# A change to a kernel

A Trainium2 kernel in raw Bass. Each change is traced through the code before it is run; then its result is given, and at the end why.

## The inputs

From the reference program:

~~~python
D_MODEL = 1024
BATCH = 1
SEQ = 256
DEPTH = 1
HEAD_DIM = 64
SB_HEADS = 8
MB_HEADS = 8
SB_WIDTH = SB_HEADS * HEAD_DIM
MB_WIDTH = MB_HEADS * HEAD_DIM
SB_QBLOCK = 128
MB_BLOCK = 256
MB_TOPK = 3
MB_QCHUNK = 64
REL_BUCKETS = 32
REL_MAX_DIST = 128
IN_WIDTH = 3 * SB_WIDTH + 3 * MB_WIDTH + 2 * D_MODEL
N_EXPERTS = 64
N_GROUPS = 8
TOPK_GROUPS = 4
TOPK_EXPERTS = 8
EXPERT_FF = 256
SHARED_FF = 256
ROUTED_SCALE = 2.5
MOE_ROW_BLOCK = 256
N_MOD = 6
EPS = 1e-6
NEG = -1e30
D_CONV = D_MODEL
CONV_WIDTH = 3
MLA_HEADS = 8
QK_NOPE = 128
QK_ROPE = 64
V_HEAD = 128
Q_LORA = 256
KV_LORA = 128
ROPE_THETA = 10000.0
Q_BLOCK = 128
MEM_LEN = 256
MEM_HEADS = 4
MEM_HEAD_DIM = D_MODEL // MEM_HEADS
N_EXPERTS_2 = 16
EXPERT_FF_2 = 1024
CAPACITY_FACTOR = 2
IN_COLS = 3 * D_CONV + Q_LORA + KV_LORA + QK_ROPE + 2 * D_MODEL
_drawn_inputs = setup_inputs
def setup_inputs(seed=0):
    out = dict(first_inputs(seed))
    for name, value in second_inputs(seed + 1).items():
        if name != "x":
            out[name + "_2"] = value
    return out
def setup_inputs(seed=0):
    import zlib
    import numpy as np
    out = dict(_drawn_inputs(seed))
    spreads = {}
    factors = {'norm_mix_g_2': 2.917,
     'conv_b_2': 4.249,
     'q_norm_g_2': 8.0,
     'kv_norm_g_2': 8.0,
     'b_gate_2': 8.0,
     'norm_mem_g_2': 8.0,
     'norm_memkv_g_2': 8.0,
     'norm_moe_g_2': 10.209,
     'norm_final_g_2': 8.031}
    for name, (base, spread) in spreads.items():
        noise = np.random.default_rng([zlib.crc32(name.encode()), seed]).standard_normal(out[name].shape)
        drawn = base * np.exp(spread * noise) if base else spread * noise
        out[name] = __import__('jax').numpy.asarray(drawn.astype(out[name].dtype))
    for name, factor in factors.items():
        out[name] = (out[name] * factor).astype(out[name].dtype)
    return out
~~~

## The kernel

This version passes the check below. Parts that the changes do not touch are left out, as marked.

~~~python
import math
from contextlib import ExitStack
import numpy as np
import concourse.bass as bass
from concourse import mybir
F32 = mybir.dt.float32
F32R = mybir.dt.float32r
I32 = mybir.dt.int32
ALU = mybir.AluOpType
ACT = mybir.ActivationFunctionType
AX = mybir.AxisListType.X
P = 128
D = 1024
KT = D // P
T = 256
# ... lines 16 to 25 left out
PLANNED = 68
EXTRA = T * TOPK // 32
# ... lines 28 to 32 left out
PIECE_AT = {_p: _u for _u, _p in enumerate((10, 11, 13, 14, 16, 17, 19, 20))}
# ... lines 34 to 44 left out
RING, SLOT = 6, 4096
# ... lines 46 to 50 left out
for _name, _rows in (("c", 8), ("b_ada", 48), ("norm1_g", 8), ("norm2_g", 8), ("final_g", 8), ("norm_mix_g_2", 8),
                     ("norm_mem_g_2", 8), ("norm_memkv_g_2", 8), ("norm_moe_g_2", 8), ("norm_final_g_2", 8)):
    VEC[_name] = (sum(n for _, n in VEC.values()), _rows)
VEC2 = {}
for _name, _rows in (("b_gate_2", 16), ("conv_w_2", 24), ("conv_b_2", 8), ("q_norm_g_2", 2), ("kv_norm_g_2", 1),
                     ("rel_bias", 8)):
    VEC2[_name] = (sum(n for _, n in VEC2.values()), _rows)
VEC2_AT = sum(n for _, n in VEC.values())
VEC_WIDTH = VEC2_AT + sum(n for _, n in VEC2.values())
# ... lines 60 to 68 left out
    before = (r[:, None] < r[None, :]).astype(np.float32)
# ... lines 70 to 77 left out
    half = MLA_ROPE // 2
# ... lines 79 to 105 left out
    large = 16 + (np.log(nf / np.float32(16)) / np.float32(math.log(8.0)) * np.float32(16)).astype(np.int32)
    bucket = np.where(n < 16, n, np.minimum(large, 31))
    onehot = (np.arange(32)[:, None] == bucket[None, :]).astype(np.float32)
    return {"cst": cst, "rope": rope, "buckets": onehot, "order": order}
ADA_FIRST, ADA = 4, 12
# ... lines 111 to 117 stand in the diff
    CHUNKS_A += [("w_ada", 512 * _j, 512, 8) for _j in ADA_BEHIND.get(_c, ())]
CHUNKS_A += [("w_branch_sb", 0, 1024, 4), ("w_branch_mb", 0, 1024, 4), ("w_out", 0, 512, 8), ("w_out", 512, 512, 8),
             ("w_ada", 512 * (ADA - 2), 512, 8), ("w_ada", 512 * (ADA - 1), 512, 8), ("shared_gate", 0, 0, 0)]
CHUNKS_B = [("w_in_2", 3072, 512, 8), ("w_in_2", 0, 512, 8), ("w_in_2", 512, 512, 8), ("w_uq_2", 0, 1536, 2), ("w_ukv_2", 0, 2048, 1)]
CHUNKS_B += [("w_in_2", _c, 512, 8) for _c in (1024, 1536, 2048, 2560, 3520, 4032, 4544, 5056)]
CHUNKS_B += [(_w, _c, 512, 8) for _w in ("w_conv_out_2", "w_mla_out_2", "w_mix_out_2", "w_mem_q_2", "w_mem_out_2")
             for _c in (0, 512)]
WHOLE = ("w_ada", "shared_gate", "w_uq_2", "w_ukv_2")
# ... lines 126 to 131 left out
SLOT_A, NA = slots_of(CHUNKS_A, 0)
SLOT_B, NAB = slots_of(CHUNKS_B, NA)
NB = NAB - NA
NU = NA - 1
# ... lines 136 to 144 stand in the diff
JOBS += ["brs_0", f"av{PAIRS - 1}", "brs_1", "brm_0", "brm_1", "brs_2", "brm_2", "brs_3", "brm_3"]
JOBS += ["out0", "out1", "out2", "ms2", "out3", "ada10", "ada11", "logit1"]
JOBS += ["hN0", "route1", "hN1", "hN2", "hN3", "gate2", "shg", "rank1", "count1", "tabT", "start1", "itemR", "itemW", "eidx"]
JOBS += ["cq", "ckv", "ms34", "sum34"] + [f"xc{j}" for j in range(2)] + ["msq"] + [f"xc{j}" for j in range(2, 4)]
JOBS += [f"qn{j}" for j in range(4)] + [f"qr{j}" for j in range(2)] + [f"kn{j}" for j in range(4)] + \
        [f"v{j}" for j in range(4)] + [f"rot{j}" for j in range(3)]
JOBS += ["fill0"]
for _p in range(HEADS // 2):
    _a, _b, _f = 2 * _p, 2 * _p + 1, 4 * _p
    JOBS += [f"ls{_a}", f"ls{_b}"] + [f"fill{_f + _n}" for _n in ((0, 1) if _p else (1, 2))]
    JOBS += [f"lp{_a}"] + ([f"fill{_f + 2}"] if _p else []) + [f"lp{_b}"] + ([] if _p else [f"fill{_f + 3}"]) + [f"lo{_a}"]
    JOBS += ([f"fill{_f + 3}"] if _p else []) + [f"lo{_b}"]
JOBS += [f"conv{j}" for j in range(4)] + [f"mla{j}" for j in range(4)] + ["mix0", "mix1", "mix2", "mix3"]
JOBS += ["mq0", "ms5", "mq1", "row5", "mq2", "mS0", "mS1", "mq3", "mP0", "mP1", "mS2", "mS3", "mO0", "mO1"]
JOBS += ["mP2", "mo0", "mP3", "mO2", "mo1", "mO3", "mo2", "mo3"]
JOBS += ["ms6", "logit2", "gN0", "row6", "route2", "gN1", "gN2", "gN3"]
JOBS += ["affT", "selT", "rank2"]
# ... lines 162 to 166 left out
for _name in JOBS + JOBS2:
    if _name in PLACED:
        AT[_name] = (PLACED[_name], sum(b == PLACED[_name] for b, _ in AT.values()))
        continue
    while (_name == "logit1" and _next % BANKS != 6) or (_name == "cq" and _next % BANKS != 4) or (_name == "ms7" and _next % BANKS <= 3):
        _next += 1
    AT[_name] = (_next % BANKS, sum(b == _next % BANKS for b, _ in AT.values()))
    _next += 1
assert len(AT) == len(JOBS) + len(JOBS2)
def last_uses(names):
    return list({AT[n][0]: n for n in names}.values())
def build(nc, a, out):
    ctx = ExitStack()
    with ctx:
        def sb(name, shape, dt=F32):
            return ctx.enter_context(nc.sbuf_tensor(name, shape, dt))
        def sem(name):
            return ctx.enter_context(nc.semaphore(name))
        ring_place = nc.sbuf_base
        sb("ring_place", [P, RING * SLOT + 8])
        ring_place += -ring_place % 32
        ring = nc.alloc_sbuf_tensor_at("ring", [P, RING, SLOT], F32, offset=ring_place)
        ring_r = nc.alloc_sbuf_tensor_at("ring_r", [P, RING, SLOT], F32R, offset=ring_place)
        NBUF, BUF = 13, KT * T
        sb("arena_place", [P, NBUF * BUF])
        place = nc.sbuf_base - NBUF * BUF * 4
        arena = nc.alloc_sbuf_tensor_at("arena", [P, NBUF * BUF], F32, offset=place)
        arena_r = nc.alloc_sbuf_tensor_at("arena_r", [P, NBUF * BUF], F32R, offset=place)
# ... lines 195 to 199 left out
        added_place = sb("added_place", [P, SLOT])
        tab_i = sb("item_table", [1, ITEMS], I32)
        psum = ctx.enter_context(nc.psum_tensor("psum", [P, 8, 512], F32))
        bias_table = nc.dram_tensor("bias_table", (HEADS, ROWS_BIAS, PAD), F32, kind="Internal").ap()
        def buf(i, n=BUF, off=0):
            return arena[:, i * BUF + off:i * BUF + off + n]
# ... lines 206 to 210 left out
        before = cst[:, C_BEFORE:C_BEFORE + P]
        after = cst[:, C_AFTER:C_AFTER + P]
# ... lines 213 to 218 left out
        merged = tiles(8)
        memK, memV = tiles(11), buf(12).rearrange("p (t f) -> p t f", t=TT)
        memN, memM = memK, tiles(1)
        sq, sq_g, sq_mem = [tiles(8), tiles(9)], tiles(7), tiles(12)
# ... lines 223 to 228 stand in the diff
        late_rows = [buf(9, 512, 0), buf(9, 512, 512)]
        onehot = buf(6, T, 768)
        bias_st = buf(2, PAD)[0:HEADS, :]
        biasT = buf(10).rearrange("p (h c) -> p h c", h=HEADS)
# ... lines 233 to 269 left out
        down_sh = added_place[:, BUF:SLOT].rearrange("p (k c) -> p k c", k=2)
# ... lines 271 to 305 left out
        PARTS = {"h1": (tiles_r(0), tiles_r(1)), "O": (tiles_r(2), tiles_r(7)),
# ... lines 307 to 309 left out
        WHOLE_X = {"h1": hT, "merged": merged, "h4": hT, "conv": gbT, "mla": oT, "yn": yn, "h5": hT}
        PART_AT = {x: i for i, x in enumerate(PARTS)}
# ... lines 312 to 322 left out
        order_in = sem("order_constants_arrived")
        wr1_in, rope_in, wr2_in = sem("router1_arrived"), sem("rope_arrived"), sem("router2_arrived")
        rbias_in = sem("router_bias_arrived")
        out_done = sem("output_written")
# ... lines 327 to 333 stand in the diff
        bank_full = [sem(f"bank{i}_full") for i in range(BANKS + 1)]
        bank_free = [sem(f"bank{i}_free") for i in range(BANKS + 1)]
        squares_ready, mean_ready, rstd_ready, normed = (sem(n) for n in ("squares_ready", "mean_ready", "rstd_ready", "normed"))
        dve_step, act_step = sem("dve_step"), sem("act_step")
        csil_ready, cs32_ready, mod_full, mod_ready = (
            sem(n) for n in ("c_silu_ready", "c_silu_wide_ready", "mod_columns_full", "mod_ready"))
# ... lines 340 to 346 left out
        w_high, w_low = sem("weights_high_ready"), sem("weights_low_ready")
        x_high, x_low = sem("activation_high_ready"), sem("activation_low_ready")
# ... lines 349 to 372 left out
        def bank(name):
            return psum[:, AT[name][0], :]
        def full(eng, name):
            eng.wait_ge(bank_full[AT[name][0]], AT[name][1] + 1)
            return bank(name)
# ... lines 378 to 381 left out
        def where(chunk_id):
            part, n = chunk_id
            chunks, at, base, loads = (CHUNKS_A, SLOT_A, 0, load_a) if part == "a" else (CHUNKS_B, SLOT_B, NA, load_b)
            s = at[n] % RING
            return s, loads[s], 16 * sum(pieces(chunks[m]) for m in range(n + 1) if at[m] % RING == s)
        def pieces(spec):
            return 2 if spec[:3] == ("w_in_2", 3072, 512) else 1
        added = [buf(11, SLOT), buf(9, SLOT)]
        ORDER2 = (0, 1, "first added", "second added", 2, 3, 4, 5)
        once = buf(5, SLOT)
# ... lines 392 to 395 left out
        def slot2(c, first):
# ... lines 397 to 407 left out
            s = (NA + NB + j) % RING
            return ring[:, s, :], load_b[s], sum(pieces(CHUNKS_B[m]) for m in range(len(CHUNKS_B)) if SLOT_B[m] % RING == s)
        def gate_and_up(c, first):
            if first and c == PARTED:
                return parted
            place = slot2(c, first)[0].rearrange("p (g k) -> p g k", g=2)
            return place[:, 0], place[:, 1]
        def split_views(k, q):
            s = where(SPLIT[k])[0]
            c = slice(q * SLOT // 4, (q + 1) * SLOT // 4)
            return ring[:, s, c], ring_r[:, s, c], ring_r[:, (s + 1) % RING, c]
        @block.sync
        def _(sp):
            def load(ap, spec, done):
                name, c0, cols, k = spec
                if spec[:3] == ("w_in_2", 3072, 512):
                    dst = ap.rearrange("p (k c) -> p k c", k=k)
                    src = a[name][0].rearrange("(k p) c -> p k c", p=P)
                    sp.dma_start(dst[:, :, 0:448], src[:, :, 3072:3520]).then_inc(done, 16)
                    sp.dma_start(dst[:, :, 448:512], src[:, :, 3456:3520]).then_inc(done, 16)
# ... lines 428 to 438 stand in the diff
            def memory_weights(c, halves=()):
                if c:
                    sp.wait_ge(kv_made, 2 * c)
                for h in range(2) if c else halves:
                    src = a["w_mem_kv_2"][0, 512 * h:512 * h + 512, 512 * c:512 * c + 512]
                    sp.dma_start(kv_w[c][h], src.rearrange("(k p) c -> p k c", p=P))\
# ... lines 445 to 451 stand in the diff
                if n == IN_A[9]:
# ... lines 453 to 458 stand in the diff
                        sp.dma_start(biasT[p0:p0 + ROWS_BIAS], bias_rows(p0)).then_inc(bias_in, 16)
            def reuse(m):
                if m in REUSED and REUSED[m] < PIECES // 2:
                    memory_weights(REUSED[m])
            def released(m, i):
                if m == RING - 1:
                    full(sp, "shg")
                else:
                    sp.wait_ge(used_a, i + ((NA if m < RING else NU) + m - RING + 1))
            def gate_or_up(m, w, e0, e1, i=0):
                reuse(m)
                c = m % RING
                done = load_a[(NA + c) % RING]
                released(m, i)
                dst = ring[:, (NA + c) % RING, :].rearrange("p (e k) -> p e k", e=2)
                for j, e in enumerate((e0, e1)):
                    sp.dma_start(dst[:, j], a[w][0, e].rearrange("(p k) f -> p (k f)", p=P)).then_inc(done, 16)
            def down(m, e0, e1, i=0):
                reuse(m)
                c = m % RING
                done = load_a[(NA + c) % RING]
                released(m, i)
                dst = ring[:, (NA + c) % RING, :].rearrange("p (e k) -> p e k", e=2)
                for j, e in enumerate((e0, e1)):
                    sp.dma_start(dst[:, j], a["w_down_e"][0, e].rearrange("(p k) f -> p (k f)", p=P)).then_inc(done, 16)
# ... lines 484 to 487 left out
            def quad(m, e, i=0):
                for g, w in enumerate(("w_gate_e", "w_up_e")):
# ... lines 490 to 493 left out
            def experts(col, n):
                at = lambda j: slice(col + j, col + j + 1) if isinstance(col, int) else bass.ds(col + j, 1)
# ... lines 496 to 513 left out
            def expert2(c, i, first):
                place, landed, _ = slot2(c, first)
                if c < 16:
                    dst = gate_and_up(c, first)
                    for g, w in enumerate(("w_exp_gate_2", "w_exp_up_2")):
                        src = a[w][0, i * 4 + (c // 4 + 4 * (not first))].rearrange("(p k) f -> p (k f)", p=P)
                        sp.dma_start(dst[g], src[:, (c % 4) * 2 * FF2:((c % 4) + 1) * 2 * FF2]).then_inc(landed, 16)
                else:
                    f0 = (c - 16) // 2 * 2 * P
                    rows = lambda j: a["w_exp_down_2"][0, i * 4 + (j + 4 * (not first)), f0:f0 + 2 * P, :]
                    if c < LAST_ROWS:
                        dst = place.rearrange("p (e k) -> p e k", e=2)
                        for j in range(2):
                            sp.dma_start(dst[:, j], rows(2 * (c % 2) + j).rearrange("(p k) f -> p (k f)", k=2)).then_inc(landed, 16)
                    else:
                        dst = place.rearrange("p (e f) -> p e f", e=4)
                        for j in range(4):
                            sp.dma_start(dst[:, j], rows(j).rearrange("(p k) f -> p k f", k=2)[:, c % 2]).then_inc(landed, 16)
            for n, spec in enumerate(CHUNKS_B):
# ... lines 533 to 535 left out
                if m < RING:
                    sp.wait_ge(used_a, turns * 6 + (NU + STEADY + m - RING + 1))
                else:
                    sp.wait_ge(used_b, m - RING + 1)
                load(ring[:, SLOT_B[n] % RING, :], spec, load_b[SLOT_B[n] % RING])
            for c in range(AHEAD + 1, 24):
                if c == ONCE:
                    full(sp, "mla3")
                elif c == PARTED:
                    full(sp, "gN3")
                elif c > PARTED:
                    sp.wait_ge(used_b, NB + c - RING2 - 1 + 2 * (c > PARTED + RING2))
                elif ORDER2[c - 1] in ("first added", "second added"):
                    full(sp, "mO3")
                else:
                    sp.wait_ge(used_b, NB + ORDER2[c - 1] - RING + 1)
# ... lines 552 to 556 left out
            for j in range(4):
                t, half = j // 2, slice(512 * (j % 2), 512 * (j % 2) + 512)
# ... lines 559 to 561 left out
        def arrived(eng, chunk_id):
            _, done, value = where(chunk_id)
            eng.wait_ge(done, value)
        def arrived_moe1(eng, m, i=None):
            s = (NA + m) % RING
            base = sum(pieces(CHUNKS_A[n]) for n in range(len(CHUNKS_A)) if SLOT_A[n] % RING == s)
            count = 16 * (base + sum(DMAS[m % RING:m + 1:RING]))
            eng.wait_ge(load_a[s], count if i is None else i * (16 * DMAS[m]) + count)
        def arrived_moe2(eng, i, c, n=0):
            _, landed, base = slot2(c, not n)
            parts = [2] * LAST_ROWS + [4] * (24 - LAST_ROWS)
            same = lambda first, last: sum(parts[m] for m in range(last) if slot2(m, first)[1] is landed)
            if n:
                eng.wait_ge(landed, i * (16 * same(False, 24)) + 16 * (base + same(True, 24) + same(False, c + 1)))
            else:
                eng.wait_ge(landed, 16 * (base + same(True, c + 1)))
        @block.scalar
        def _(act):
            A = nc.scalar.activation
            def copy_out(name, dst, src=None):
                src = full(act, name) if src is None else src
                frees(A(dst, src, ACT.Copy), name)
            turns_a = [None]
            def high(k, quarters=range(4)):
# ... lines 586 to 594 stand in the diff
                        if part == "a":
                            if m >= RING:
                                act.wait_ge(used_a, m - RING + 1)
                        elif m - NA < RING:
                            act.wait_ge(used_a, turns_a[0] * 6 + (STEADY + m - RING + 1 + NU - NA))
                        else:
                            act.wait_ge(used_b, m - NA - RING + 1)
                    whole, _, hi = split_views(k, q)
                    A(hi, whole, ACT.Copy).then_inc(w_high, 1)
            def x_high_part(name, half):
                for q in (4 * half, 4 * half + 2):
                    k = slice(q, q + 2)
                    A(PARTS[name][0][:, k, :], WHOLE_X[name][:, k, :], ACT.Copy).then_inc(x_high, 1)
# ... lines 608 to 620 left out
                A(rstd, rstd, ACT.Ln).then_inc(act_step, 1)
                act.wait_ge(act_step, count)
                A(rstd, rstd, ACT.Exp, scale=-0.5).then_inc(rstd_ready, 1)
            def ada_copy(n):
                if n >= 2:
# ... lines 626 to 642 stand in the diff
                        m = 4 * (c - (c > 2)) + 2 * j
                        if m < 12:
                            act.wait_ge(bias_out, 16)
                        copy_out(nm, QK[:, m:m + 2, :], full(act, nm).rearrange("p (k t) -> p k t", t=T))
                    else:
                        copy_out(nm, V1[:, j, 512 * (c // 3):512 * (c // 3) + 512])
                for n in ADA_BEHIND.get(c, ()):
                    ada_copy(n)
                if c == 4:
                    rms_act(2, rstd_mem)
            o_hi = PARTS["O"][0]
            for p in range(PAIRS + 1):
# ... lines 655 to 679 left out
                if p == PAIRS:
                    high(11, (0, 1))
# ... lines 682 to 684 left out
                if p < PAIRS:
                    high(7 + p, (0, 1))
# ... lines 687 to 690 left out
                    high(7 + p, (2, 3))
                    nm = f"in{6 + p}_1"
                    copy_out(nm, G1[:, 4 * p + 2:4 * p + 4, :], full(act, nm).rearrange("p (k t) -> p k t", t=T))
            high(11, (2, 3))
# ... lines 695 to 698 left out
            for half in range(2):
                act.wait_ge(merged_ready, 2 * half + 2)
                if half == 0:
                    high(12)
                x_high_part("merged", half)
            high(13)
# ... lines 705 to 713 left out
            for j in range(4):
# ... lines 715 to 718 left out
                dst = hN_hi[:, t, :].rearrange("p (k c) -> p c k", k=KT)[:, 64 * half:64 * half + 64, :]
                A(dst, full(act, nm).rearrange("p (c k) -> p c k", k=KT), ACT.Copy).then_inc(hn_high, 1)
# ... lines 721 to 725 left out
            def moe1_pass(p, m, gu, j, i3=0, i12=0, late=0):
                d = 2 if gu == 4 else 1
                act.wait_ge(used_a, i12 + (NU + m + gu))
# ... lines 729 to 748 left out
                act.wait_ge(used_a, i12 + (NU + m + gu + d))
# ... lines 750 to 764 left out
            def squares_of_x(j, done, dst=sq[1]):
                A(dst[:, 2 * j:2 * j + 2, :], xT[:, 2 * j:2 * j + 2, :], ACT.Square).then_inc(done, 1)
            def high_pair(name, j):
                A(PARTS[name][0][:, 2 * j:2 * j + 2, :], hT[:, 2 * j:2 * j + 2, :], ACT.Copy).then_inc(x_high, 1)
# ... lines 769 to 811 left out
            for p in range(HEADS // 2):
                h0, h1 = 2 * p, 2 * p + 1
# ... lines 814 to 856 left out
            high(kb + 18)
            high(kb + 19)
# ... lines 859 to 862 left out
            def memory_exp(s):
                act.wait_ge(at_max, 2 * HEADS + s + 1)
                for t in range(TT):
                    ins = A(at_p[s % 2][:, t * T:(t + 1) * T], bank(f"mS{s}")[:, t * T:(t + 1) * T], ACT.Exp,
                            bias=mx2[:, s % 2, t:t + 1], scale=row_scale[:, t:t + 1], accum_out=sm2[:, s % 2, t:t + 1])
                frees(ins, f"mS{s}")
            mo_hi = PARTS["mo"][0]
# ... lines 870 to 873 left out
            high(kb + 20)
# ... lines 875 to 890 left out
            for t in range(TT):
                ins = A(rt2[:, t, :], bank("route2")[:, t * E2:(t + 1) * E2], ACT.Exp, bias=mx2[:, 0, t:t + 1],
                        scale=row_rstd[:, t:t + 1], accum_out=sm2[:, 0, t:t + 1])
            frees(ins, "route2")
            for j in range(4):
                nm = f"gN{j}"
                t, half = j // 2, j % 2
                dst = hN[:, t, :].rearrange("p (k c) -> p c k", k=KT)[:, 64 * half:64 * half + 64, :]
                frees(A(dst, full(act, nm).rearrange("p (c k) -> p c k", k=KT), ACT.Copy, scale=row_rstd[:, t:t + 1]), nm)
# ... lines 900 to 923 left out
        def _(dve):
# ... lines 925 to 929 left out
                return steps[0]
            def after_step(n=None):
                dve.wait_ge(dve_step, steps[0] if n is None else n)
            def low_part(k, quarters=range(4)):
# ... lines 934 to 940 stand in the diff
                hi, lo = PARTS[name]
                for q in (4 * half, 4 * half + 2):
                    k = slice(q, q + 2)
                    dve.wait_ge(x_high, 4 * PART_AT[name] + q // 2 + 1)
                    V.tensor_tensor(lo[:, k, :], WHOLE_X[name][:, k, :], hi[:, k, :].bitcast(F32), ALU.subtract).then_inc(x_low, 1)
# ... lines 946 to 950 left out
            def squares(src, sqb, j, gain_sq=None):
                if gain_sq is None:
                    k = slice(2 * j, 2 * j + 2)
# ... lines 954 to 964 left out
            def scaled(n, dst, src, gain):
                dve.wait_ge(rstd_ready, n + 1)
                for k in range(KT):
                    ins = V.scalar_tensor_tensor(dst[:, k, :], src[:, k, :], gain(k), rstd_of(n), ALU.mult, ALU.mult)
# ... lines 969 to 979 left out
            frees(V.tensor_copy(part_x, full(dve, "ms1")[:, 0:T]), "ms1")
            mean_of_parts("sum1", rstd_of(1))
            dve.wait_ge(rstd_ready, 1)
            dve.wait_ge(x_in, 16)
            for j in range(4):
                k = slice(2 * j, 2 * j + 2)
                step(V.tensor_tensor(hT[:, k, :], xT[:, k, :], rstd_of(1).unsqueeze(1).to_broadcast([P, 2, T]), ALU.mult))
            NF = 4 * ADA_FIRST
            for half in range(2):
                dve.wait_ge(mod_full, 2 * half + 2)
                part = lambda ap: ap[:, 0:NF].rearrange("p (a c) -> p a c", a=2)[:, :, 4 * half:4 * half + 4]
                V.tensor_tensor(part(mod), part(psum[:, 7, :]), part(vcols("b_ada")), ALU.add).then_inc(mod_ready, 1)
                dve.wait_ge(mod_ready, half + 1)
                h = slice(4 * half, 4 * half + 4)
                step(V.scalar_tensor_tensor(gs[:, h], mod[:, 8 + 4 * half:12 + 4 * half], 1.0, vcols("norm1_g")[:, h], ALU.add, ALU.mult))
                after_step()
                for k in range(4 * half, 4 * half + 4):
# ... lines 997 to 1010 stand in the diff
                        squares(memN, sq_mem, j)
                if c == 3:
                    frees(V.tensor_copy(part_mem, full(dve, "ms0")[:, 0:T]), "ms0")
                if c == 4:
                    mean_of_parts("sum0", rstd_mem)
            o_hi32, o_lo = PARTS["O"][0].bitcast(F32), PARTS["O"][1]
            blocks = lambda ap: ap.rearrange("p h (b c) -> p h b c", b=3)[:, :, 0::2, :]
            mask_blocks = before.unsqueeze(1).unsqueeze(1).to_broadcast([P, 2, 2, P])
            for p in range(PAIRS + 1):
# ... lines 1020 to 1054 left out
                if p == PAIRS:
                    low_part(11, (0, 1))
                if p:
                    ps = full(dve, f"av{p - 1}").rearrange("p (b t) -> p b t", b=2)
                    dve.wait_ge(x_high, 4 * PART_AT["O"] + p)
                    frees(V.tensor_tensor(o_lo[:, p - 1::4, :], ps, o_hi32[:, p - 1::4, :], ALU.subtract), f"av{p - 1}")
                if p < PAIRS:
                    low_part(7 + p, (0, 1))
# ... lines 1063 to 1068 left out
                    low_part(7 + p, (2, 3))
            low_part(11, (2, 3))
            evacuated(dve, f"av{PAIRS - 1}")
            dve.sem_inc(x_low, 4)
            dve.wait_ge(mod_full, ADA - 2)
# ... lines 1074 to 1191 left out
            def item_part(w, nm):
                ps = full(dve, nm)[:, 0:TT * (PLANNED + EXTRA)].rearrange("p (t s) -> p t s", t=TT)
                dst = items[:, w, :, 0:PLANNED + EXTRA]
# ... lines 1195 to 1288 left out
            def gather_copy(n, width, c0, count):
                dve.wait_ge(gathered, count)
                b = psum[:, 4 + 3 * (n % 2), :]
                if width == T:
                    dst, src = xg1[:, 2 * n:2 * n + 2, c0:c0 + T], b.rearrange("p (k c) -> p k c", k=2)
                else:
                    dst, src = xg1[:, n, c0:c0 + width], b[:, 0:width]
                V.tensor_copy(dst, src).then_inc(g_copied, 1)
# ... lines 1297 to 1378 left out
            def low_pair(name, j):
                hi, lo = PARTS[name]
                k = slice(2 * j, 2 * j + 2)
                dve.wait_ge(x_high, 4 * PART_AT[name] + j + 1)
                V.tensor_tensor(lo[:, k, :], WHOLE_X[name][:, k, :], hi[:, k, :].bitcast(F32), ALU.subtract).then_inc(x_low, 1)
            def low_gained(j):
                hi, lo = PARTS["h4"]
                dve.wait_ge(x_high, 4 * PART_AT["h4"] + j + 1)
# ... lines 1387 to 1389 left out
                ins.then_inc(x_low, 1)
# ... lines 1391 to 1571 left out
            for h in range(MEMH):
                ps = full(dve, f"mO{h}").rearrange("p (k t) -> p k t", t=T)
                dve.wait_ge(x_high, 4 * PART_AT["mo"] + h + 1)
# ... lines 1575 to 1577 left out
            dve.sem_inc(x_low, 4)
# ... lines 1579 to 1666 left out
        def _(pe):
# ... lines 1668 to 1670 left out
            def start(name):
                opened.append(name)
                b, use = AT[name]
                if use:
                    pe.wait_ge(bank_free[b], use)
                return bank(name)
            def done(ins, name):
                ins.then_inc(bank_full[AT[name][0]], 1)
            def product(ps_of, w, x, arriving=None, gives=None):
                name, k0 = x
                hi, lo = (part[:, k0:k0 + w[0].shape[1], :] for part in PARTS[name])
                nk = w[0].shape[1]
                for k in range(nk):
                    if (k0 + k) % 2 == 0:
                        pe.wait_ge(x_low, 4 * PART_AT[name] + (k0 + k) // 2 + 1)
                        if arriving is not None:
                            pe.wait_ge(w_low, 4 * arriving + k // 2 + 1)
                    for i, (a_, b_) in enumerate(((w[0], hi), (w[0], lo), (w[1], hi))):
                        ins = ps_of(a_, b_, k, k == 0 and i == 0, k == nk - 1 and i == 2)
                        if gives is not None and k == 0 and i == 0:
                            ins.then_inc(*gives)
                return ins
            def project(name, w, x, m, arriving=None, gives=None):
                ps = start(name)
                for t in range(2):
                    c = slice((m + t) * P, (m + t + 1) * P)
                    ins = product(lambda a_, b_, k, first, last: mm(ps[:, t * T:(t + 1) * T], a_[:, k, c], b_[:, k, :],
# ... lines 1698 to 1700 left out
            def half_project(ps, w, x, m, t):
                c = slice(m * P, (m + 1) * P)
                return product(lambda a_, b_, k, first, last: mm(ps[:, t * T:(t + 1) * T], a_[:, k, c], b_[:, k, :],
                                                                 start=first, stop=last, skip_group_check=True), w, x)
            def project_rows(name, w, x, t, arriving=None, gives=None):
                ps = start(name)
                done(product(lambda a_, b_, k, first, last: mm(ps, b_[:, k, t * P:(t + 1) * P], a_[:, k, :],
# ... lines 1708 to 1723 left out
            def mean_square(n, sqb, ks=range(KT)):
                ps = start(f"ms{n}") if ks[0] == 0 else bank(f"ms{n}")
# ... lines 1726 to 1732 left out
            def chunk(part, n, whole=True):
                name, _, cols, k = (CHUNKS_A if part == "a" else CHUNKS_B)[n]
                s = where((part, n))[0]
                v = lambda ap: ap[:, 0:k * cols].rearrange("p (k c) -> p k c", k=k)
                if name in WHOLE:
                    arrived(pe, (part, n))
                    return v(ring[:, s, :])
                if whole:
                    pe.wait_ge(w_low, 4 * SPLIT_AT[(part, n)] + 4)
                return v(ring_r[:, (s + 1) % RING, :]), v(ring_r[:, s, :])
            chunk_a = lambda n, cols=None: chunk("a", n)
            chunk_b = lambda n, cols=None: chunk("b", n)
# ... lines 1745 to 1752 left out
            def columns(n, place=None, rows=None, gives=None):
                evacuated(pe, f"ada{n}")
                place = psum[:, 7, 4 * ADA_ORDER[n]:4 * ADA_ORDER[n] + 4] if place is None else place
                rows = ada_rows[n % 2] if rows is None else rows
                for b in range(4):
                    ins = mm(place[:, b:b + 1], rows[:, b * P:(b + 1) * P], sel_col, start=True, stop=True)
                    if gives is not None and b == 0:
# ... lines 1760 to 1766 stand in the diff
                for k in range(2):
                    for q in range(4):
                        ins = mm(ps[32 * q:32 * q + 32, :], cs32[:, 2 * q + k, :], w[:, 2 * q + k, :],
                                 start=(k == 0), stop=(k == 1))
                        if gives is not None and k == 0 and q == 0:
                            ins.then_inc(*gives)
# ... lines 1773 to 1779 stand in the diff
                    pe.wait_ge(mod_ready, 2)
            def norm_sums(name, sqb, ready):
                ps = start(f"ms{name}")
                done(column_sums(ps, 0, sqb, ready), f"ms{name}")
            def norm_total(name, part):
                evacuated(pe, f"ms{name}")
# ... lines 1786 to 1827 stand in the diff
                if c == 4:
                    norm_total(0, part_mem)
                held = (used_a, 2)
                if c == 5:
                    full(pe, f"in{c}_1")
                    used(used_a)
                    held = None
                for i, n in enumerate(ADA_BEHIND.get(c, ())):
                    modulation(n, IN_A[c] + 1 + i, held)
                    held = None
            for j in range(2):
                for c in range(6):
                    evacuated(pe, f"in{c}_{j}")
# ... lines 1841 to 1843 left out
            def attend(p):
# ... lines 1845 to 1847 left out
                for b, pr in ((0, sc_a), (1, sc_pT)):
                    o = b * T
                    for t in range(TT):
                        for i in range(2):
                            v = V1[:, t, b * 512 + (2 * p + i) * HD:b * 512 + (2 * p + i + 1) * HD]
                            src, dst = (pr[:, i, 0:T], (o, o + T)) if t == 0 else (pr[:, i, T:W3], (o + P, o + T))
                            ins = mm(ps[64 * i:64 * i + 64, dst[0]:dst[1]], v, src, start=(t == 0), stop=(t == 1), skip_group_check=True)
                done(ins, f"av{p}")
            halves = (slice(0, 64), slice(64, 128))
            for p in range(PAIRS):
                start(f"zz{p}")
                q, k = [QK[r, p, :] for r in halves], [QK[r, 4 + p, :] for r in halves]
                for i in range(2):
                    ins = mm(psum[:, i, 0:T], k[i][:, 0:P], q[i], start=True, stop=True)
                    if p and i == 0:
                        ins.then_inc(used_a, 2)
# ... lines 1864 to 1873 left out
                w_g = chunk_a(IN_A[6 + p], 512)
                project(f"in{6 + p}_0", w_g, ("h1", 0), 0)
                if p == 1:
                    columns(ADA - 3).then_inc(mod_full, 1)
# ... lines 1878 to 1880 left out
                half_project(ps, w_g, ("h1", 0), 2, 0)
                pe.wait_ge(sb_rest, p + 1)
                start(f"skip{p}")
                for i in range(2):
                    ps_i = psum[:, i, :]
                    mm(ps_i[:, 0:T], after, sc_lr[:, i, 0:T], start=True, stop=False, skip_group_check=True)
                    mm(ps_i[:, P:T], ones, sc_lr[:, i, T:W3], start=False, stop=False, skip_group_check=True)
                    ins = mm(ps_i[:, T:W3], after, sc_lr[:, i, T:W3], start=False, stop=True, skip_group_check=True)
# ... lines 1889 to 1896 left out
                done(half_project(ps, w_g, ("h1", 0), 3, 1), f"in{6 + p}_1")
            def branch(name, w, k0, m, ks, arriving=None, gives=None):
                hi, lo = (part[:, k0:k0 + 4, :] for part in PARTS["O"])
                ps = start(name) if ks[0] == 0 else bank(name)
                for t in range(2):
                    c = slice((m + t) * P, (m + t + 1) * P)
                    for k in ks:
                        if t == 0 and arriving is not None:
                            pe.wait_ge(w_low, 4 * arriving + k + 1)
# ... lines 1906 to 2019 left out
            def scatter1(j, m0, m1, opens=False):
                for m in range(m0, m1):
                    for y in (y_hi, y_lo):
                        ins = mm(acc(m), y[:, m * P:(m + 1) * P], PT1[j], start=(opens and m % 2 == 0 and y is y_hi), stop=False,
                                 skip_group_check=True)
# ... lines 2025 to 2059 left out
            def moe1_pass(p, m, j, kind, prev, i3=0, turn_i=None, copied=None, nxt=None, turned_next=None, late=0):
                gu, d = (2, 1) if len(kind) == 2 else (4, 2)
                held = lambda s: ring[:, (NA + m + s) % RING, :].rearrange("p (e k f) -> p e k f", e=2, f=FF1)
# ... lines 2063 to 2075 left out
                for g in range(2):
# ... lines 2077 to 2088 left out
                    ins.then_inc(used_a, gu // 2)
# ... lines 2090 to 2134 left out
                for half in range(2):
# ... lines 2136 to 2142 left out
                    if half:
                        ins.then_inc(used_a, d)
# ... lines 2145 to 2192 left out
            hi, lo = PARTS["h4"]
            latents = [start("cq"), start("ckv")]
            for q in range(4):
                pe.wait_ge(x_low, 4 * PART_AT["h4"] + q + 1)
                pe.wait_ge(w_low, 4 * SPLIT_AT[("b", 0)] + q + 1)
# ... lines 2198 to 2277 left out
            def latent_scores(p):
                pair = (2 * p, 2 * p + 1)
                ps = [start(f"ls{s}") for s in pair]
                for i, s in enumerate(pair):
                    for t in range(TT):
                        mm(ps[i][:, t * T:(t + 1) * T], qnT[:, s, t * P:(t + 1) * P], knT[:, s, :], start=(t == 0), stop=False,
                           skip_group_check=True)
# ... lines 2285 to 2315 left out
            for p in range(HEADS // 2):
                h0, h1 = 2 * p, 2 * p + 1
# ... lines 2318 to 2369 left out
            def memory_project(j, w, heads, gives=None):
                hi, lo = PARTS["mo"]
# ... lines 2372 to 2562 left out
def laid_out(inputs):
# ... lines 2564 to 2572 left out
    columns = lambda v: v[0].T.reshape(KT, P, T).transpose(1, 0, 2).reshape(P, KT * T)
# ... lines 2574 to 2590 left out
~~~

## The check

Each version is built for the chip and then run in the instruction-level simulator with its race detector on. The run must end, and the outputs must be finite and agree with the reference within bounds. A version can fail by a data race, a semaphore race, a deadlock, NaN or inf, wrong values, a read of memory that it has not written, or a refusal by the build. The simulator fills memory that was never written with NaN and refuses most reads of bytes that still belong to an earlier tile.

## Change 1, to the kernel above

~~~diff
--- before.py
+++ after.py
@@ -111,7 +111,8 @@
 ADA_BEHIND = {2: (4,), 3: (5, 6), 4: (7, 8), 5: (9,)}
 ADA_ORDER = (0, 2, 1, 3) + tuple(range(ADA_FIRST, ADA))
 IN_A = {}
-CHUNKS_A = [("w_ada", 512 * ADA_ORDER[_j], 512, 8) for _j in range(ADA_FIRST)]
+ADA_RING = 2
+CHUNKS_A = [("w_ada", 512 * ADA_ORDER[_j], 512, 8) for _j in range(ADA_RING)]
 for _c in range(10):
     IN_A[_c] = len(CHUNKS_A)
     CHUNKS_A += [("w_in", 512 * _c, 512, 8)]
@@ -136,9 +137,11 @@
 SPLIT = [("a", n) for n, c in enumerate(CHUNKS_A) if c[0] not in WHOLE] + \
         [("b", n) for n, c in enumerate(CHUNKS_B) if c[0] not in WHOLE]
 SPLIT_AT = {x: k for k, x in enumerate(SPLIT)}
+def split_count(k, q):
+    return 4 * (q // 2) + 2 * k + q % 2 + 1 if k < 2 else 4 * k + q + 1
 JOBS = ["rel"]
-JOBS += ["ms1", "sum1"] + [f"ada{_j}" for _j in range(ADA_FIRST)]
-for _c in range(6):
+JOBS += ["ms1", "sum1", "ada0", "ada1", "in0_0", "in0_1", "ada2", "in1_0", "ada3", "in1_1"]
+for _c in range(2, 6):
     JOBS += [f"in{_c}_{_j}" for _j in range(2)] + {3: ["ms0"], 4: ["sum0"]}.get(_c, []) + [f"ada{_j}" for _j in ADA_BEHIND.get(_c, ())]
 for _p in range(PAIRS):
     JOBS += [f"zz{_p}", f"ss{_p}", f"in{6 + _p}_0"] + ([f"av{_p - 1}"] if _p else []) + [f"in{6 + _p}_1", f"skip{_p}", f"pT{_p}"]
@@ -223,6 +226,7 @@
         kv_w = [[buf(i).rearrange("p (k c) -> p k c", k=4) for i in (4,)] + [added_place[:, 0:BUF].rearrange("p (k c) -> p k c", k=4)]
                 for c in range(PIECES // 2)]
         up_sh = buf(12).rearrange("p (k f) -> p k f", k=KT)
+        ada_away = [buf(11, SLOT), buf(4, SLOT)]
         csil = buf(6, 8, 256)
         cs32 = items.rearrange("p a t i -> p (a t i)")[:, 0:256].rearrange("p (k c) -> p k c", k=KT)
         ada_rows = [buf(6, 512, 1024), buf(6, 512, 1536)]
@@ -327,7 +331,8 @@
         load_a = [sem(f"ring_slot{i}_loaded_a") for i in range(RING)]
         load_b = [sem(f"ring_slot{i}_loaded_b") for i in range(RING)]
         load_x = [sem(f"added_slot{i}_loaded") for i in range(RING2 - RING)]
-        first_in = sem("first_input_half_loaded")
+        first_in = [sem(f"first_input_half_loaded{i}") for i in range(2)]
+        load_away = [sem(f"modulation_block_loaded{i}") for i in range(2)]
         load_ahead = sem("block_ahead_loaded")
         load_once, load_parted = sem("first_turn_slot_loaded"), sem("first_turn_parted_slot_loaded")
         used_a, used_b = sem("chunks_used_a"), sem("chunks_used_b")
@@ -428,11 +433,6 @@
                 elif name == "shared_gate":
                     dst = ap[:, 0:KT * FF1].rearrange("p (k f) -> p k f", k=KT)
                     sp.dma_start(dst, a["w_gate_sh"][0].rearrange("(k p) f -> p k f", p=P)).then_inc(done, 16)
-                elif spec == CHUNKS_A[IN_A[0]]:
-                    dst = ap.rearrange("p (k c) -> p k c", k=k)
-                    for h, landed in enumerate((first_in, done)):
-                        sp.dma_start(dst[:, 4 * h:4 * h + 4, :], a[name][0, 512 * h:512 * h + 512, 0:cols].rearrange("(k p) c -> p k c", p=P))\
-                          .then_inc(landed, 16)
                 else:
                     sp.dma_start(ap[:, 0:k * cols].rearrange("p (k c) -> p k c", k=k),
                                  a[name][0, :, c0:c0 + cols].rearrange("(k p) c -> p k c", p=P)).then_inc(done, 16)
@@ -445,7 +445,23 @@
                       .then_inc(kv_in, 16)
             sp.dma_start(vec[:, :], a["vectors"]).then_inc(vec_in, 16)
             sp.dma_start(xT, a["x_columns"].rearrange("p (k t) -> p k t", t=T)).then_inc(x_in, 16)
+            def input_half(c, h, landed):
+                s = SLOT_A[IN_A[c]] % RING
+                dst = ring[:, s, :].rearrange("p (k c) -> p k c", k=KT)
+                sp.dma_start(dst[:, 4 * h:4 * h + 4, :],
+                             a["w_in"][0, 512 * h:512 * h + 512, 512 * c:512 * c + 512].rearrange("(k p) c -> p k c", p=P))\
+                  .then_inc(load_a[s] if landed is None else landed, 16)
+            for n in range(ADA_RING):
+                load(ring[:, SLOT_A[n], :], CHUNKS_A[n], load_a[SLOT_A[n]])
+            for c in range(2):
+                input_half(c, 0, first_in[c])
+            for n in range(2):
+                load(ada_away[n], ("w_ada", 512 * ADA_ORDER[ADA_RING + n], 512, 8), load_away[n])
+            for c in range(2):
+                input_half(c, 1, None)
             for n, spec in enumerate(CHUNKS_A):
+                if n <= IN_A[1]:
+                    continue
                 if SLOT_A[n] >= RING:
                     sp.wait_ge(used_a, SLOT_A[n] - RING + 1)
                 load(ring[:, SLOT_A[n] % RING, :], spec, load_a[SLOT_A[n] % RING])
@@ -453,6 +469,7 @@
                     memory_weights(0, (1,))
                     sp.dma_start(down_sh, a["w_down_sh"][0].rearrange("(k p) c -> p k c", p=P)).then_inc(down_sh_in, 16)
                 if n == IN_A[3]:
+                    full(sp, "ada2")
                     sp.dma_start(memN, a["mem_columns"].rearrange("p (k t) -> p k t", t=T)).then_inc(mem_in, 16)
                     sp.wait_ge(bias_out, 16)
                     for p0 in range(0, P, ROWS_BIAS):
@@ -586,9 +603,9 @@
                 if k >= len(SPLIT):
                     return
                 for q in quarters:
-                    if k == 0 and q == 0:
-                        act.wait_ge(first_in, 16)
-                    if q == (2 if k == 0 else 0):
+                    if k < 2 and q == 0:
+                        act.wait_ge(first_in[k], 16)
+                    if q == (2 if k < 2 else 0):
                         arrived(act, SPLIT[k])
                         part, n = SPLIT[k]
                         m = (SLOT_A if part == "a" else SLOT_B)[n] + 1
@@ -626,17 +643,21 @@
                     act.wait_ge(mod_full, n - 1)
                 copy_out(f"ada{n}", ada_rows[n % 2])
             rms_act(1, rstd_of(1))
-            for n in range(3):
+            for n in range(2):
                 ada_copy(n)
             act.wait_ge(normed, 1)
             x_high_part("h1", 0)
+            high(0, (0, 1))
+            high(1, (0, 1))
+            ada_copy(2)
             ada_copy(3)
-            high(0, (0, 1))
             act.wait_ge(normed, 2)
             x_high_part("h1", 1)
             high(0, (2, 3))
+            high(1, (2, 3))
             for c in range(6):
-                high(1 + c)
+                if c < 5:
+                    high(2 + c)
                 for j in range(2):
                     nm = f"in{c}_{j}"
                     if c in (0, 1, 3, 4):
@@ -934,7 +955,7 @@
                 if k >= len(SPLIT):
                     return
                 for q in quarters:
-                    dve.wait_ge(w_high, 4 * k + q + 1)
+                    dve.wait_ge(w_high, split_count(k, q))
                     whole, lo, hi = split_views(k, q)
                     V.tensor_tensor(lo, whole, hi.bitcast(F32), ALU.subtract).then_inc(w_low, 1)
             def x_low_part(name, half):
@@ -997,14 +1018,16 @@
                     ins = V.tensor_scalar(hT[:, k, :], hT[:, k, :], gs[:, k:k + 1], mod[:, k:k + 1], ALU.mult, ALU.add)
                 ins.then_inc(normed, 1)
                 x_low_part("h1", half)
-                low_part(0, (0, 1) if half == 0 else (2, 3))
+                for k in range(2):
+                    low_part(k, (0, 1) if half == 0 else (2, 3))
             for c in range(6):
                 if c == 5:
                     dve.wait_ge(rstd_ready, 2)
                     for k in range(KT):
                         ins = V.scalar_tensor_tensor(memN[:, k, :], memN[:, k, :], vcol("norm_memkv_g_2", k), rstd_mem, ALU.mult, ALU.mult)
                     ins.then_inc(mem_normed, 1)
-                low_part(1 + c)
+                if c < 5:
+                    low_part(2 + c)
                 if c == 2:
                     dve.wait_ge(mem_in, 16)
                     for j in range(4):
@@ -1760,7 +1783,11 @@
                         ins.then_inc(*gives)
                 return ins
             def modulation(n, place, gives=None):
-                w = chunk_a(place, 512)
+                if ADA_RING <= n < ADA_FIRST:
+                    pe.wait_ge(load_away[n - ADA_RING], 16)
+                    w = ada_away[n - ADA_RING].rearrange("p (k c) -> p k c", k=KT)
+                else:
+                    w = chunk_a(place, 512)
                 if n == 0:
                     pe.wait_ge(cs32_ready, 1)
                 ps = start(f"ada{n}")
@@ -1773,7 +1800,7 @@
                 done(ins, f"ada{n}")
                 if ADA_FIRST < n < ADA - 2:
                     columns(n - 1, gives=(used_a, 1)).then_inc(mod_full, 1)
-                elif n != ADA - 2:
+                elif n != ADA - 2 and not ADA_RING <= n < ADA_FIRST:
                     full(pe, f"ada{n}")
                     used(used_a, 1)
                 if n == ADA_FIRST:
@@ -1786,42 +1813,50 @@
                 done(mm(start(f"sum{name}")[:, 0:T], ones, part, start=True, stop=True), f"sum{name}")
             norm_sums(1, sq[1], x_squared)
             norm_total(1, part_x)
-            for n in range(ADA_FIRST):
-                if n:
-                    if n == 3:
-                        pe.wait_ge(mod_ready, 1)
-                    columns(n - 1).then_inc(mod_full, 1)
+            n0 = IN_A[9] - 9
+            def input_products(c, half, j, ts=range(2), gives=None):
+                hi, lo = PARTS["h1"]
+                w = chunk("a", IN_A[c], whole=False)
+                name = f"in{c}_{j}"
+                ps = bank(name) if half or ts[0] else start(name)
+                for t in ts:
+                    cols = slice((2 * j + t) * P, (2 * j + t + 1) * P)
+                    for k in range(4 * half, 4 * half + 4):
+                        if j == 0 and t == 0 and k % 2 == 0:
+                            pe.wait_ge(x_low, 4 * PART_AT["h1"] + k // 2 + 1)
+                            pe.wait_ge(w_low, split_count(c, k // 2))
+                        for i, (a_, b_) in enumerate(((w[0], hi), (w[0], lo), (w[1], hi))):
+                            ins = mm(ps[:, t * T:(t + 1) * T], a_[:, k, cols], b_[:, k, :], start=(t == 0 and k == 0 and i == 0),
+                                     stop=(k == KT - 1 and i == 2), skip_group_check=True)
+                            if gives is not None and t == 0 and k == 4 * half and i == 0:
+                                ins.then_inc(*gives)
+                if half and ts[-1] == 1:
+                    done(ins, name)
+            for n in range(ADA_RING):
                 modulation(n, n)
-            columns(ADA_FIRST - 1).then_inc(mod_full, 1)
-            n0 = IN_A[9] - 9
-            def project_by_halves(w):
-                hi, lo = PARTS["h1"]
-                for half in range(2):
-                    for j in range(2):
-                        name = f"in0_{j}"
-                        ps = bank(name) if half else start(name)
-                        for t in range(2):
-                            c = slice((2 * j + t) * P, (2 * j + t + 1) * P)
-                            for k in range(4 * half, 4 * half + 4):
-                                if j == 0 and t == 0 and k % 2 == 0:
-                                    pe.wait_ge(x_low, 4 * PART_AT["h1"] + k // 2 + 1)
-                                    pe.wait_ge(w_low, k // 2 + 1)
-                                for i, (a_, b_) in enumerate(((w[0], hi), (w[0], lo), (w[1], hi))):
-                                    ins = mm(ps[:, t * T:(t + 1) * T], a_[:, k, c], b_[:, k, :], start=(t == 0 and k == 0 and i == 0),
-                                             stop=(k == KT - 1 and i == 2), skip_group_check=True)
-                        if half:
-                            done(ins, name)
-            held = None
-            for c in range(6):
+                columns(n).then_inc(mod_full, 1)
+            input_products(0, 0, 0)
+            input_products(0, 0, 1)
+            modulation(2, None)
+            input_products(1, 0, 0)
+            modulation(3, None)
+            pe.wait_ge(mod_ready, 1)
+            columns(2).then_inc(mod_full, 1)
+            input_products(1, 0, 1, range(1))
+            columns(3).then_inc(mod_full, 1)
+            input_products(1, 0, 1, range(1, 2))
+            for c in range(2):
+                for j in range(2):
+                    input_products(c, 1, j, gives=(used_a, 2) if c and not j else None)
+            held = (used_a, 2)
+            for c in range(2, 6):
                 w = chunk("a", IN_A[c], whole=False)
-                if c == 0:
-                    project_by_halves(w)
                 for j in range(2):
                     arriving = None if j else SPLIT_AT[("a", IN_A[c])]
                     gives = None if j else held
                     if c in (2, 5):
                         project_rows(f"in{c}_{j}", w, ("h1", 0), j, arriving, gives)
-                    elif c:
+                    else:
                         project(f"in{c}_{j}", w, ("h1", 0), 2 * j, arriving, gives)
                 if c == 3:
                     norm_sums(0, sq_mem, squares_ready)
~~~

### Trace

1. The hunks in order, without judgement.
- `CHUNKS_A`: opens with `ADA_RING = 2` modulation blocks instead of 4, so every later ring slot number drops by 2.
- `split_count(k, q)` is new. `JOBS` is reordered to ada0, ada1, in0_0, in0_1, ada2, in1_0, ada3, in1_1, which sets the PSUM banks.
- `ada_away` is new: `buf(11, SLOT)` (arena 11, 12) and `buf(4, SLOT)` (arena 4, 5).
- Semaphores: `first_in` becomes two, and `load_away` holds two.
- SP: input halves of in0 and in1 are loaded separately. The loop skips `n <= IN_A[1]`, and the `memN` load gets `full(sp, "ada2")`.
- ACT: `first_in[k]` for k < 2, a new order of copies and `high`, and `high(2 + c)` for c < 5 in place of `high(1 + c)`.
- DVE: `split_count` waits, `low_part` for chunks 0 and 1 by halves, then `low_part(2 + c)`.
- PE: `modulation` reads `ada_away` for n = 2, 3 and gives no `used_a` there. `input_products` replaces `project_by_halves`, and the loop starts at c = 2.

2. Ring slots. `slots_of` is left out. A split chunk writes its high part to `(s + 1) % RING`, waits with `m = SLOT + 1`, and is released by `(used_a, 2)`, so it holds two slots; a w_ada chunk is released by 1. New numbering: ada0 0, ada1 1, in0 2-3, in1 4-5, in2 6-7, ada4 8, in3 9-10, ada5 11, ada6 12, in4 13-14, ada7 15, ada8 16, in5 17-18.

3. Do the early loads count correctly? in0 has s = 2 and in1 has s = 4. Each `input_half(c, 1, None)` adds 16 to `load_a[s]`, and `where` asks 16 for the first load of that slot. The first halves go to their own `first_in[c]`. Since `if n <= IN_A[1]: continue` skips n = 0..3, nothing is loaded twice. Closed.

4. Do the split counters agree? ACT order is chunk 0 quarters 0, 1, chunk 1 quarters 0, 1, then chunk 0 quarters 2, 3 and chunk 1 quarters 2, 3. `split_count` gives 1, 2; 3, 4; 5, 6; 7, 8. Chunk 2 quarter 0 gives 9. DVE subtracts in the same order, and PE waits with `split_count(c, k // 2)`. Closed by these numbers.

5. Is `ada_away` overwritten or reused too soon? `memN` is arena 11 and is loaded after `full(sp, "ada2")`. Arena 12 (`sq_mem`) is written only after `mem_in`. Matmuls complete in program order, as the Trainium skill's TensorE page states, so a consumer of a later `in0_0` full also follows the ada3 reads. Other early users of arena 4 and 5 are on left-out lines; no claim is made there.

6. Modulation columns in bank 7. DVE reads bank 7 for half 0 after `mod_full` 2. `pe.wait_ge(mod_ready, 1)` precedes `columns(2)`, so PE does not write during that read. `columns(3)` brings `mod_full` to 4 for half 1. ACT's `ada_copy(2)` needs 1 and `ada_copy(3)` needs 2, both already given. Closed.

7. Accumulation in `in1_1`, split around `columns(3)`. Only t = 0, k = 0, i = 0 has start, and `columns(3)` writes bank 7, another bank. The t = 1 columns find cleared bits and overwrite, as the PSUM page of the Trainium skill describes for a first matmul without the flag. Sound. The start order also matches the new `JOBS`.

8. Releases of `used_a`, by hand. ada0 gives 1 and ada1 gives 2. `gives=(used_a, 2)` on the first second-half matmul of in1 gives 4 (in0). The first matmul of in2 gives 6 (in1). `modulation(4, ..., held)` gives 8 (in2), and `used(used_a, 1)` after `full(pe, "ada4")` gives 9. After in3, `modulation(5, ..., held)` gives 11. Then `columns(n - 1, gives=(used_a, 1))`, that is `columns(4)`, gives 12. `modulation(6)` runs its matmuls and then gives 13 only on the first matmul of `columns(5)`, which begins with `evacuated(pe, f"ada{n}")` for ada5.

9. ACT waits for the free high-part slot, `act.wait_ge(used_a, m - RING + 1)`, now one chunk further ahead.
- c = 0: `high(2)` is in2, m = 7, needs 2. Present.
- c = 1: `high(3)` is in3, m = 10, needs 5. The load at slot 9 needs 4, given in in1's second half. The first matmul of in2 gives 6; its weights came from `high(2)`. Passes.
- c = 2: `high(4)` is in4, m = 14, needs 9. ada4's matmuls need no further ACT copy except banks already freed, so 9 arrives. ACT then copies in2 and calls `ada_copy(4)`.
- c = 3: `high(5)` is in5, m = 18, needs 13. The load of in5 at slot 17 needs 12, which arrives after `columns(4)`.

10. Can 13 arrive while ACT stands in `high(5)`? The thirteenth release is ada6's slot 12, signalled inside `columns(5)`. PE stops before it until the bank of ada5 is freed. That freeing is `copy_out(f"ada{n}", ada_rows[n % 2])` in `ada_copy(5)`, called by `for n in ADA_BEHIND.get(c, ()): ada_copy(n)` at c = 3, after `high(5)` in the same trip. ACT is in order, so it cannot reach that copy. PE's queue stands at `columns(5)` and issues nothing later. The cycle is ACT `used_a >= 13`, PE `columns(5)`, ACT `ada_copy(5)`.

11. Is the count off by a constant? The earlier numbering has in4 at 15-16 and in5 at 19-20. At c = 3 the old `high(4)` needs 11, equal to the release through ada4. At c = 4 the old `high(5)` needs 15, which `columns(5)` gives after ACT's c = 3 trip has called `ada_copy(5)`. The same counting fits those waits exactly, so the two-slot reading stands and the fault comes from looking two chunks ahead across the pair ada5, ada6.

12. Remaining places. DVE `low_part(5)` waits for `w_high` of chunk 5 and stops with ACT. SP waits on further `used_a` values. Neither can add to `used_a`. Nothing else in the printed code increments it in this interval.

13. Weighing. The early reordering, counters and bank 7 accesses close. The circular wait in step 10 depends on no timing: every schedule reaches it during the c = 3 trip, before any output. The forecast is a deadlock between ScalarE and TensorE, with `used_a` held at 12 while 13 is awaited.

Verdict before the run: it deadlocks (chance of passing: 4 in 100).

### Result

The version deadlocked.

~~~text
DeadlockException: Deadlock detected!
simulate(): machine quiescent with 35 timeline(s) still parked — deadlock:
  core 0 I-13272: parked on SemWait { wait: SyncWait { sync_type: semaphore, id: 96, ant_name: Some("barrier_Pool_Activation_PE_DVE_SP_gather"), wait_mode: sem_ge_imm, wait_value: Some(4), wait_reg: None }, receive_overhead_ns: 8 }
  core 0 I-1759: parked on SemWait { wait: SyncWait { sync_type: semaphore, id: 140, ant_name: Some("chunks_used_a"), wait_mode: sem_ge_imm, wait_value: Some(13), wait_reg: None }, receive_overhead_ns: 8 }
  core 0 I-2819: parked on SemWait { wait: SyncWait { sync_type: semaphore, id: 182, ant_name: Some("weights_high_ready"), wait_mode: sem_ge_imm, wait_value: Some(21), wait_reg: None }, receive_overhead_ns: 7 }
[cut]
~~~

## Trying a fix

Step 10 found it: the parked `chunks_used_a` wait for 13 is ScalarE's in `high(5)`. `weights_high_ready` at 21 is `low_part(5)` behind it, as in step 12. `high(2 + c)` set it off; at c = 3 `ada_copy(5)` must precede the wait. The message is cut.

~~~diff
--- before.py
+++ after.py
@@ -657,5 +657,5 @@
             high(1, (2, 3))
             for c in range(6):
-                if c < 5:
+                if c < 5 and c != 3:
                     high(2 + c)
                 for j in range(2):
@@ -670,4 +670,6 @@
                 for n in ADA_BEHIND.get(c, ()):
                     ada_copy(n)
+                if c == 3:
+                    high(5)
                 if c == 4:
                     rms_act(2, rstd_mem)
~~~

With ada5 and ada6 copied first, `columns(5)` raises `used_a` to 13 and `high(5)` proceeds. The order of `w_high` stays chunk 4, 5, 6. At c = 4, `high(6)` needs 16: in4's release gives 15 and `columns(6)` gives 16, with ada6 already copied. The copies of in3, ada5 and ada6 do not need chunk 5. The remaining risk is a hidden early user of arena 4, 5, 11 or 12, or a fault later in the run. Chance of passing: 80 in 100.

The patched version passed the check.

The run confirms that the reordered trip completes, and it found no misuse of arenas 4, 5, 11 or 12 (not run on a chip). The patch cures the cycle: `ada_copy(5)` now comes before `high(5)`, whose wait is unchanged. It gives up the splitting of chunk 5 ahead of the copies of in3, ada5 and ada6. `high(6)` stays early at c = 4.

## Why change 1 failed

The rule is that an in-order engine must not wait for a release that depends on work standing later in its own stream. Here the release of ada6's slot is attached to a matmul of `columns(5)`, behind `evacuated(pe, f"ada{n}")`.

Before the change, `high(1 + c)` reached in5 at c = 4, after `ada_copy(5)` of trip c = 3. The code's own program orders and semaphore counts decide it, so a chip would hang too (not run).

The trace in hindsight. Step 10 decided it, on the counts of steps 8 and 9, which recount to the same slots and waits. The definition of `evacuated` is left out too: step 10 reads it as a wait for the copy that frees the bank, and the passing patch, which only moves `high(5)` behind those copies, agrees with that. Step 2 inferred the two-slot layout because `slots_of` is left out; the reported 13 agrees with it for in5. Step 5 left early users of arena 4 and 5 open. The deadlock does not settle that, but the patched version keeps `ada_away` unchanged and passed. Step 12's account of VectorE holds, and step 11 names what protected `high(5)` before.

To carry over. When a prefetch with a ring-release wait is moved a trip earlier on an in-order engine, count which instruction gives the awaited release, and check that it does not depend on any work the same engine issues after the wait.
